# Reordering the expert weight stream of the MoE stage and giving the transposed hidden activations two buffers

A Trainium2 kernel in raw Bass, reviewed for correctness before it was run.

## The reference

~~~python
import math
import jax, jax.numpy as jnp
from jax import lax
import numpy as np
D_MODEL = 1024
BATCH = 1
SEQ = 256
DEPTH = 2
CHUNK = 64
BLOCK = 128
N_META = 16
PAD_FRONT = BLOCK - N_META
HEAD_DIM = 64
SB_WIDTH = D_MODEL // 2
SB_HEADS = SB_WIDTH // HEAD_DIM
RWKV_WIDTH = D_MODEL // 2
RWKV_HEADS = RWKV_WIDTH // HEAD_DIM
DECAY_RANK = max(32, round(1.8 * D_MODEL ** 0.5 / 32) * 32)
AAA_RANK = max(32, round(1.8 * D_MODEL ** 0.5 / 32) * 32)
MV_RANK = max(32, round(1.3 * D_MODEL ** 0.5 / 32) * 32)
GATE_RANK = max(32, round(0.6 * D_MODEL ** 0.8 / 32) * 32)
RWKV_COLS = 3 * RWKV_WIDTH + DECAY_RANK + AAA_RANK + GATE_RANK
RWKV_SPLITS = (RWKV_WIDTH, RWKV_WIDTH + DECAY_RANK, 2 * RWKV_WIDTH + DECAY_RANK,
               3 * RWKV_WIDTH + DECAY_RANK, 3 * RWKV_WIDTH + DECAY_RANK + AAA_RANK)
RWKV_GN_EPS = 64e-5
SWA_Q_HEADS = 8
SWA_KV_HEADS = 2
SWA_GROUPS = SWA_Q_HEADS // SWA_KV_HEADS
SWA_WIDTH = SWA_Q_HEADS * HEAD_DIM
SWA_KV_WIDTH = SWA_KV_HEADS * HEAD_DIM
WINDOW = 128
WINDOW_CHUNKS = WINDOW // CHUNK
N_REL_BUCKETS = 32
REL_MAX_DIST = 128
N_BRANCH = 3
IN_SPLITS = (3 * SB_WIDTH, 3 * SB_WIDTH + RWKV_COLS, 3 * SB_WIDTH + RWKV_COLS + SWA_WIDTH + 2 * SWA_KV_WIDTH)
N_IN = IN_SPLITS[2] + N_BRANCH * D_MODEL
D_FF = (D_MODEL * 7) // 2
N_EXPERTS = 8
TOP_K = 2
N_DENSE = (DEPTH + 1) // 2
N_MOE = DEPTH // 2
N_VRES = DEPTH - 1
RMS_EPS = 1e-6
NEG_INF = -1e30
kernel_name = "hybrid_sb_rwkv7_swa_moe_trunk"
def rms_norm(x, g):
    xf = x.astype(jnp.float32)
    y = xf * lax.rsqrt(jnp.mean(xf * xf, axis=-1, keepdims=True) + RMS_EPS)
    return (y * g.astype(jnp.float32)).astype(x.dtype)
def shift_right(t):
    return jnp.pad(t, ((0, 0), (1, 0), (0, 0)))[:, :-1]
def chunk_id(pos):
    return jnp.where(pos >= BLOCK, 1 + (pos - BLOCK) // CHUNK, 0)
def t5_bucket(n):
    n = jnp.maximum(n, 0)
    max_exact = N_REL_BUCKETS // 2
    nf = jnp.maximum(n, 1).astype(jnp.float32)
    large = max_exact + (jnp.log(nf / max_exact) / math.log(REL_MAX_DIST / max_exact)
                         * (N_REL_BUCKETS - max_exact)).astype(jnp.int32)
    large = jnp.minimum(large, N_REL_BUCKETS - 1)
    return jnp.where(n < max_exact, n, large)
def stick_breaking_attention(q, k, v):
    P = q.shape[1]
    scale = HEAD_DIM ** -0.5
    outs = []
    for b in range(P // BLOCK):
        kl = (b + 1) * BLOCK
        z = jnp.einsum('bihd,bjhd->bhij', q[:, b * BLOCK:kl], k[:, :kl]).astype(jnp.float32) * scale
        tpos = b * BLOCK + jnp.arange(BLOCK)
        spos = jnp.arange(kl)
        mask = (spos[None, :] < tpos[:, None]) & (spos[None, :] >= PAD_FRONT)
        log_rest = jnp.where(mask, jax.nn.log_sigmoid(-z), 0.0)
        after = lax.cumsum(log_rest, axis=3, reverse=True) - log_rest
        attn = jnp.where(mask, jnp.exp(jax.nn.log_sigmoid(z) + after), 0.0)
        outs.append(jnp.einsum('bhij,bjhd->bihd', attn.astype(v.dtype), v[:, :kl]))
    return jnp.concatenate(outs, axis=1)
def rwkv7_recurrence(r, w, k, v, kk, a):
    B, L, H, N = r.shape
    def step(S, inp):
        r_t, w_t, k_t, v_t, kk_t, a_t = inp
        sa = jnp.einsum('bhvk,bhk->bhv', S, -kk_t)
        S = (S * w_t[:, :, None, :] + sa[..., None] * (kk_t * a_t)[:, :, None, :]
             + v_t[..., None] * k_t[:, :, None, :])
        return S, jnp.einsum('bhvk,bhk->bhv', S, r_t)
    xs = tuple(jnp.moveaxis(t, 1, 0) for t in (r, w, k, v, kk, a))
    _, ys = lax.scan(step, jnp.zeros((B, H, N, N), jnp.float32), xs)
    return jnp.moveaxis(ys, 0, 1)
def rwkv7_time_mix(pb, xn, v_first, mu, w0, w2, a0, a2, g2, k_k, k_a, r_k, ln_g, ln_b, vres):
    B, L, _ = pb.shape
    f32 = jnp.float32
    pm = pb + (shift_right(pb) - pb) * mu
    r, xw, k, v, xa, xg = jnp.split(pm, RWKV_SPLITS, axis=-1)
    decay = jnp.exp(-jnp.exp(-jax.nn.softplus(-(w0 + jnp.tanh(xw) @ w2).astype(f32)) - 0.5))
    if vres is not None:
        mu_v, vw1, vw2, vb = vres
        xv = xn + (shift_right(xn) - xn) * mu_v
        v = v + (v_first - v) * jax.nn.sigmoid(vb + (xv @ vw1) @ vw2)
    a = jax.nn.sigmoid(a0 + xa @ a2)
    g = jax.nn.sigmoid(xg) @ g2
    heads = lambda t: t.reshape(B, L, RWKV_HEADS, HEAD_DIM).astype(f32)
    kk = heads(k * k_k)
    kk = kk / jnp.maximum(jnp.sqrt(jnp.sum(kk * kk, axis=-1, keepdims=True)), 1e-12)
    k = k * (1 + (a - 1) * k_a)
    rh, kh, vh, ah = heads(r), heads(k), heads(v), heads(a)
    y = rwkv7_recurrence(rh, heads(decay), kh, vh, kk, ah)
    mean = jnp.mean(y, axis=-1, keepdims=True)
    var = jnp.mean(jnp.square(y - mean), axis=-1, keepdims=True)
    y = ((y - mean) * lax.rsqrt(var + RWKV_GN_EPS)).reshape(B, L, RWKV_WIDTH) * ln_g + ln_b
    bonus = jnp.sum(rh * kh * r_k, axis=-1, keepdims=True) * vh
    y = (y + bonus.reshape(B, L, RWKV_WIDTH)) * g
    return y.astype(pb.dtype), v
def swa_sink_attention(q, k, v, k_meta, v_meta, rel_bias, sinks):
    B, P = q.shape[:2]
    nb = P // BLOCK
    scale = HEAD_DIM ** -0.5
    qb = q.reshape(B, nb, BLOCK, SWA_KV_HEADS, SWA_GROUPS, HEAD_DIM)
    def band(t):
        tp = jnp.pad(t, ((0, 0), (BLOCK, 0), (0, 0), (0, 0))).reshape(B, nb + 1, BLOCK, SWA_KV_HEADS, HEAD_DIM)
        return jnp.concatenate([tp[:, :-1], tp[:, 1:]], axis=2)
    kb, vb = band(k), band(v)
    s_band = jnp.einsum('bnikgd,bnjkd->bnkgij', qb, kb).astype(jnp.float32) * scale
    s_meta = jnp.einsum('bnikgd,bmkd->bnkgim', qb, k_meta).astype(jnp.float32) * scale
    qpos = (jnp.arange(nb) * BLOCK)[:, None] + jnp.arange(BLOCK)[None, :]
    kpos = (jnp.arange(nb) * BLOCK - BLOCK)[:, None] + jnp.arange(2 * BLOCK)[None, :]
    mpos = PAD_FRONT + jnp.arange(N_META)
    dc = chunk_id(qpos)[:, :, None] - chunk_id(kpos)[:, None, :]
    mask = (kpos[:, None, :] >= BLOCK) & (dc >= 0) & (dc < WINDOW_CHUNKS)
    def bias(dist):
        bt = rel_bias[t5_bucket(dist)].reshape(dist.shape + (SWA_KV_HEADS, SWA_GROUPS))
        return jnp.transpose(bt, (0, 3, 4, 1, 2)).astype(jnp.float32)
    s_band = jnp.where(mask[None, :, None, None], s_band + bias(qpos[:, :, None] - kpos[:, None, :])[None], NEG_INF)
    s_meta = s_meta + bias(qpos[:, :, None] - mpos[None, None, :])[None]
    sink = jnp.broadcast_to(sinks.reshape(SWA_KV_HEADS, SWA_GROUPS)[None, None, :, :, None, None].astype(jnp.float32),
                            s_band.shape[:-1] + (1,))
    p = jax.nn.softmax(jnp.concatenate([s_band, s_meta, sink], axis=-1), axis=-1)
    p_band = p[..., :2 * BLOCK].astype(v.dtype)
    p_meta = p[..., 2 * BLOCK:2 * BLOCK + N_META].astype(v.dtype)
    o = (jnp.einsum('bnkgij,bnjkd->bnikgd', p_band, vb)
         + jnp.einsum('bnkgim,bmkd->bnikgd', p_meta, v_meta))
    return o.reshape(B, P, SWA_WIDTH)
def swiglu(x, wg, wu, wd):
    return (jax.nn.silu(x @ wg) * (x @ wu)) @ wd
def moe_swiglu(x, router, wg, wu, wd):
    logits = (x @ router).astype(jnp.float32)
    top_val, top_idx = lax.top_k(logits, TOP_K)
    top_w = jax.nn.softmax(top_val, axis=-1)
    gates = jnp.sum(jax.nn.one_hot(top_idx, N_EXPERTS, dtype=jnp.float32) * top_w[..., None], axis=-2)
    y = jnp.zeros_like(x)
    for e in range(N_EXPERTS):
        y = y + gates[..., e:e + 1].astype(x.dtype) * swiglu(x, wg[e], wu[e], wd[e])
    return y
def setup_inputs(seed: int = 0) -> dict:
    key = jax.random.key(seed)
    ks = iter(jax.random.split(key, 48))
    nrm = lambda shape, s: jax.random.normal(next(ks), shape, jnp.float32) * s
    uni = lambda shape, lo, hi: jax.random.uniform(next(ks), shape, jnp.float32, lo, hi)
    gain = lambda shape: 1.0 + nrm(shape, 0.05)
    D, RW = D_MODEL, RWKV_WIDTH
    return {
        "x": nrm((BATCH, SEQ, D), 1.0),
        "meta_tokens": nrm((N_META, D), 1.0),
        "rel_bias": nrm((N_REL_BUCKETS, SWA_Q_HEADS), 0.5),
        "norm_mix": gain((DEPTH, D)),
        "w_in": nrm((DEPTH, D, N_IN), D ** -0.5),
        "tshift_mu": uni((DEPTH, RWKV_COLS), 0.0, 1.0),
        "rwkv_w0": uni((DEPTH, RW), -6.0, 0.0),
        "rwkv_w2": nrm((DEPTH, DECAY_RANK, RW), 0.5 * DECAY_RANK ** -0.5),
        "rwkv_a0": nrm((DEPTH, RW), 0.5),
        "rwkv_a2": nrm((DEPTH, AAA_RANK, RW), AAA_RANK ** -0.5),
        "rwkv_g2": nrm((DEPTH, GATE_RANK, RW), GATE_RANK ** -0.5),
        "rwkv_k_k": 0.85 + nrm((DEPTH, RW), 0.05),
        "rwkv_k_a": gain((DEPTH, RW)),
        "rwkv_r_k": nrm((DEPTH, RWKV_HEADS, HEAD_DIM), 0.1),
        "rwkv_ln_g": gain((DEPTH, RW)),
        "rwkv_ln_b": nrm((DEPTH, RW), 0.02),
        "vres_mu": uni((N_VRES, D), 0.0, 1.0),
        "vres_w1": nrm((N_VRES, D, MV_RANK), D ** -0.5),
        "vres_w2": nrm((N_VRES, MV_RANK, RW), MV_RANK ** -0.5),
        "vres_b": nrm((N_VRES, RW), 0.1),
        "sinks": nrm((DEPTH, SWA_Q_HEADS), 1.0),
        "w_proj_a": nrm((DEPTH, SB_WIDTH, D), SB_WIDTH ** -0.5),
        "w_proj_b": nrm((DEPTH, RW, D), RW ** -0.5),
        "w_proj_c": nrm((DEPTH, SWA_WIDTH, D), SWA_WIDTH ** -0.5),
        "w_out": nrm((DEPTH, D, D), D ** -0.5),
        "norm_ffn": gain((DEPTH, D)),
        "dense_w_gate": nrm((N_DENSE, D, D_FF), D ** -0.5),
        "dense_w_up": nrm((N_DENSE, D, D_FF), D ** -0.5),
        "dense_w_down": nrm((N_DENSE, D_FF, D), D_FF ** -0.5),
        "moe_router": nrm((N_MOE, D, N_EXPERTS), D ** -0.5),
        "moe_w_gate": nrm((N_MOE, N_EXPERTS, D, D_FF), D ** -0.5),
        "moe_w_up": nrm((N_MOE, N_EXPERTS, D, D_FF), D ** -0.5),
        "moe_w_down": nrm((N_MOE, N_EXPERTS, D_FF, D), D_FF ** -0.5),
        "norm_final": gain((D,)),
    }
def reference(x, meta_tokens, rel_bias, norm_mix, w_in, tshift_mu, rwkv_w0, rwkv_w2, rwkv_a0, rwkv_a2,
              rwkv_g2, rwkv_k_k, rwkv_k_a, rwkv_r_k, rwkv_ln_g, rwkv_ln_b, vres_mu, vres_w1, vres_w2, vres_b,
              sinks, w_proj_a, w_proj_b, w_proj_c, w_out, norm_ffn, dense_w_gate, dense_w_up, dense_w_down,
              moe_router, moe_w_gate, moe_w_up, moe_w_down, norm_final):
    B = x.shape[0]
    h = jnp.concatenate([jnp.broadcast_to(meta_tokens[None].astype(x.dtype), (B, N_META, D_MODEL)), x], axis=1)
    L = h.shape[1]
    pad = lambda t: jnp.pad(t, ((0, 0), (PAD_FRONT, 0), (0, 0), (0, 0)))
    v_first = None
    for i in range(DEPTH):
        xn = rms_norm(h, norm_mix[i])
        proj = xn @ w_in[i]
        pa, pb, pc, pg = jnp.split(proj, IN_SPLITS, axis=-1)
        qa, ka, va = [t.reshape(B, L, SB_HEADS, HEAD_DIM) for t in jnp.split(pa, 3, axis=-1)]
        ya = stick_breaking_attention(pad(qa), pad(ka), pad(va))[:, PAD_FRONT:].reshape(B, L, SB_WIDTH)
        vres = None if i == 0 else (vres_mu[i - 1], vres_w1[i - 1], vres_w2[i - 1], vres_b[i - 1])
        yb, v_b = rwkv7_time_mix(pb, xn, v_first, tshift_mu[i], rwkv_w0[i], rwkv_w2[i], rwkv_a0[i], rwkv_a2[i],
                                 rwkv_g2[i], rwkv_k_k[i], rwkv_k_a[i], rwkv_r_k[i], rwkv_ln_g[i], rwkv_ln_b[i], vres)
        if i == 0:
            v_first = v_b
        qc, kc, vc = jnp.split(pc, (SWA_WIDTH, SWA_WIDTH + SWA_KV_WIDTH), axis=-1)
        qc = qc.reshape(B, L, SWA_Q_HEADS, HEAD_DIM)
        kc = kc.reshape(B, L, SWA_KV_HEADS, HEAD_DIM)
        vc = vc.reshape(B, L, SWA_KV_HEADS, HEAD_DIM)
        yc = swa_sink_attention(pad(qc), pad(kc), pad(vc), kc[:, :N_META], vc[:, :N_META],
                                rel_bias, sinks[i])[:, PAD_FRONT:]
        ga, gb, gc = jnp.split(jax.nn.sigmoid(pg), N_BRANCH, axis=-1)
        merged = ga * (ya @ w_proj_a[i]) + gb * (yb @ w_proj_b[i]) + gc * (yc @ w_proj_c[i])
        h = h + merged @ w_out[i]
        hn = rms_norm(h, norm_ffn[i])
        j = i // 2
        if i % 2 == 0:
            h = h + swiglu(hn, dense_w_gate[j], dense_w_up[j], dense_w_down[j])
        else:
            h = h + moe_swiglu(hn, moe_router[j], moe_w_gate[j], moe_w_up[j], moe_w_down[j])
    return rms_norm(h, norm_final)[:, N_META:]
_drawn_inputs = setup_inputs
def setup_inputs(seed=0):
    import zlib
    import numpy as np
    out = dict(_drawn_inputs(seed))
    spreads = {}
    factors = {'rwkv_ln_b': 7.01, 'vres_b': 2.942, 'sinks': 8.0}
    for name, (base, spread) in spreads.items():
        noise = np.random.default_rng([zlib.crc32(name.encode()), seed]).standard_normal(out[name].shape)
        drawn = base * np.exp(spread * noise) if base else spread * noise
        out[name] = __import__('jax').numpy.asarray(drawn.astype(out[name].dtype))
    for name, factor in factors.items():
        out[name] = (out[name] * factor).astype(out[name].dtype)
    return out
~~~

## The kernel before

This version passed the check below.

Parts that the change does not touch are left out, as marked.

~~~python
from contextlib import ExitStack
import numpy as np
import concourse.bass as bass
from concourse import mybir
F32 = mybir.dt.float32
F32R = mybir.dt.float32r
I32 = mybir.dt.int32
U32 = mybir.dt.uint32
ALU = mybir.AluOpType
ACT = mybir.ActivationFunctionType
AX = mybir.AxisListType
P = 128
D = 1024
KT = D // P
SEQ, META = 256, 16
T = SEQ + META
DEPTH = 2
HD = 64
HALF = D // 2
NP_ = HALF // P
CH = 64
PADC = 48
TP = T + PADC
NCH = TP // CH
NXC = SEQ // CH
FF = 3584
FG = FF // 512
NE = 8
SLOTS = 128
PASSES = -(-SEQ // SLOTS)
N_IN = 7200
COL_R, COL_W, COL_K, COL_V, COL_A, COL_G = 1536, 2048, 2112, 2624, 3136, 3200
COL_CQ, COL_CK, COL_GATE = 3360, 3872, 4128
NBUCKET = 32
LINE = 336
LINE_TOP = T - 1
RING = 3
DENSE_BLOCKS = (range(0, 4), range(4, FG))
EPS = 1e-6
GN_EPS = 64e-5
DECAY_SCALE = -float(np.exp(-0.5))
QS = HD ** -0.5
CONST_COLS = {}
# ... lines 44 to 49 left out
NCONST = _at
PARAM_COLS = {}
# ... lines 52 to 58 left out
NPARAM = _at
PER_LAYER = dict(
# ... lines 61 to 70 left out
def weight_chunks(w_in, w_a, w_b, w_c, w_out, dg, du, dd):
    out = []
    rows = lambda w: w.rearrange("(k p) n -> p k n", p=P)
    for l in range(DEPTH):
# ... lines 75 to 89 left out
        for h in range(2):
            cols(f"E{h}", COL_GATE + 512 * h, 512)
        for b, wp in enumerate((w_a, w_b, w_c)):
            for h in range(2 if b else 0):
                cols(f"G{b}{h}", COL_GATE + D * b + 512 * h, 512)
# ... lines 95 to 104 left out
        if l == 0:
            for block in DENSE_BLOCKS:
                for f in block:
                    for nm, w in (("DG", dg), ("DU", du)):
                        wr = rows(w[0])
                        out.append((l, f"{nm}{f}", "k",
                                    [(slice(0, 4), 0, 512, wr[:, 0:4, 512 * f:512 * f + 512]),
                                     (slice(4, 8), 0, 512, wr[:, 4:8, 512 * f:512 * f + 512])]))
# ... lines 113 to 116 left out
def build_trunk(nc, x, meta, w_in, w_a, w_b, w_c, w_out, dg, du, dd, router, mg, mu_, md, w2, a2, g2, vw1, vw2,
                rel_bias, consts, params, out):
    chunks = weight_chunks(w_in, w_a, w_b, w_c, w_out, dg, du, dd)
    position = {(l, n): i for i, (l, n, _, _) in enumerate(chunks)}
    MOE0 = len(chunks)
    split_half, first_split = {}, {0: None, 1: None, "dense": None}
# ... lines 123 to 130 left out
    BASE = halves
    line = nc.dram_tensor("bias_line", (NE, CH, LINE), F32, kind="Internal").ap()
    with ExitStack() as ctx:
        def sb(name, shape, dt=F32):
            return ctx.enter_context(nc.sbuf_tensor(name, shape, dt))
        sems = {}
        def S(name):
            if name not in sems:
                sems[name] = ctx.enter_context(nc.semaphore(name))
# ... lines 140 to 154 left out
        router_sb = sb("router_sb", [P, KT, NE])
        relb = sb("relb", [NBUCKET, NE])
        lin = sb("lin", [NE, LINE])
        bias0 = sb("bias0", [P, 4, 80])
        biasb = sb("biasb", [P, 4, P])
        biasm = sb("biasm", [P, 3, 4, META])
        biasq = sb("biasq", [64, 2, META])
        at_ya = -(-nc.sbuf_base // 32) * 32
        yA = sb("yA", [P, NP_, T])
        at_yc = -(-nc.sbuf_base // 32) * 32
        yC = sb("yC", [P, NP_, T])
        VF = sb("VF", [P, NP_, TP])
        rstd = sb("rstd", [P, T])
        egc = sb("egc", [P, NP_, NCH])
        state = sb("state", [P, NP_, CH])
        small = sb("small", [P, 64])
        def pinned(name, shape, offset):
            return nc.alloc_sbuf_tensor_at(name, shape, F32R, offset=offset)
        at1 = -(-nc.sbuf_base // 32) * 32
        area1 = sb("area1", [P, 2 * 3 * 2048])
        at2 = -(-nc.sbuf_base // 32) * 32
        area2 = sb("area2", [P, 12544])
        WH = [pinned(f"WH{i}", [P, 2048], at1 + 4 * 2048 * 2 * i) for i in range(3)]
        WL = [pinned(f"WL{i}", [P, 2048], at1 + 4 * 2048 * (2 * i + 1)) for i in range(3)]
        XGH, XGL, HTH, HTL = [pinned(nm, [P, 1024 if i < 2 else 512], at2 + 4 * o)
                              for i, (nm, o) in enumerate((("XGH", 8448), ("XGL", 9472), ("HTH", 10496), ("HTL", 11008)))]
        XL = pinned("XL", [P, KT, T + 1], at_xn)
        YL = [pinned("YL0", [P, NP_, T], at_ya), pinned("YL1", [P, NP_, TP], at2), pinned("YL2", [P, NP_, T], at_yc)]
        ML, XH = pinned("ML", [P, KT, T], at2 + 4 * 4 * TP), pinned("XH", [P, KT, T], at2 + 4 * (4 * TP + 2 * KT * T + 4 * T))
        MH_ = XH
        YH = [pinned(f"YH{b}", [P, NP_, T], at2 + 4 * (4 * TP + 3 * KT * T + 4 * T + b * NP_ * T)) for b in range(3)]
        FXH = pinned("FXH", [P, KT, T], at2)
        FHH, FHL = [pinned(nm, [P, 16, T], at2 + 4 * (KT * T + i * 16 * T)) for i, nm in enumerate(("FHH", "FHL"))]
        PS = ctx.enter_context(nc.psum_tensor("PS", [P, 8, 512], F32))
        def C(name, lo=0, n=None):
            o, w = CONST_COLS[name]
            return cst[:, o + lo:o + (w if n is None else lo + n)]
        def prm_col(l, name, i):
            o, w = PARAM_COLS[name]
            return prm[:, l, o + i:o + i + 1]
        def carve(area, specs):
            got, o = [], 0
            for shape in specs:
                n = int(np.prod(shape))
                v = area[:, o:o + n]
                if len(shape) == 2:
                    v = v.rearrange("p (a b) -> p a b", b=shape[1])
                if len(shape) == 3:
                    v = v.rearrange("p (a b c) -> p a b c", b=shape[1], c=shape[2])
                got.append(v)
# ... lines 205 to 213 left out
        EG = area1[:, area1.shape[1] - KT * T:].rearrange("p (a b) -> p a b", b=T)
        assert area1.shape[1] - KT * T >= 14 * 512 + 28 * CH
        R, K, V, LW, G, AI, KK, DD, GT = carve(area2, [(4, TP)] * 9)
        (PX,) = carve(area2[:, 9 * 4 * TP:], [(3, TP)])
        Y, BN = LW, G
# ... lines 219 to 221 left out
        LWG, SV = G, KK
# ... lines 223 to 226 left out
        STREAM = dict(mm=1, tt=1, t=1, ti=5, ttc=5, lv=5, cp=1, p=5, pw=5, d=5, x=1, xc=1, u=1, uc=1, ubd=1,
# ... lines 228 to 230 left out
        N_TILES = 15
        N_UNITS = (5, 4)
# ... lines 233 to 236 left out
        def link(eng, ins, name):
            n_linked[name] = n_linked.get(name, 0) + 1
            ins.then_inc(S(name), 1)
            eng.wait_ge(S(name), n_linked[name])
        ENGINES = ("pe", "act", "dve")
        stage_no = dict.fromkeys(ENGINES, 0)
        def end_stage(eng, who):
            stage_no[who] += 1
            eng.drain().then_inc(S(f"{who}_stage"), 1)
            for other in ENGINES:
                if other != who:
                    eng.wait_ge(S(f"{other}_stage"), stage_no[who])
        def bc(v, shape, axis):
            return v.unsqueeze(axis).broadcast_to(shape)
        N_SETUP = 10
        block = ctx.enter_context(nc.Block())
        landed_at = []
        total = [0] * RING
        for i, (_, _, kind, _) in enumerate(chunks):
            total[i % RING] += 256 if kind == "q" else 32
            landed_at.append(total[i % RING])
        landed_moe0 = list(total)
        MOE_ORDER = []
        for f in range(FG):
            MOE_ORDER.append(("g", f))
            if f:
                MOE_ORDER.append(("d", f - 1))
            MOE_ORDER.append(("u", f))
        MOE_ORDER.append(("d", FG - 1))
        assert len(MOE_ORDER) % RING == 0
        PER_BUF = len(MOE_ORDER) // RING
        HALVES = 2 * len(MOE_ORDER)
        POOL_COLS = 768
        assert HALVES % 3 == 0
        first_half = {key: 2 * i for i, key in enumerate(MOE_ORDER)}
        def used(n, kind, f, half=1):
            return n * HALVES + (first_half[(kind, f)] + half + 1 + BASE)
        half_chunk = [name for name in split_half for _ in range(2)]
        def after_half(events, l, name, half):
            return events.setdefault(split_half[(l, name)] + half + 2, [])
        def split_stage(work, first, count, events, done=0):
            for g in range(first, first + count + 2):
                if first + done <= g < first + count:
                    work(g)
                for do, *args in events.get(g, []):
                    do(*args)
        def at_half(events, kind, f, half, later):
            events.setdefault(min(first_half[(kind, f)] + half + later, HALVES - 1), [])
            return events[min(first_half[(kind, f)] + half + later, HALVES - 1)]
        def expert_loads(sp, e, n, run, last):
            for i, (kind, f) in enumerate(MOE_ORDER):
                b = (MOE0 + i) % RING
                w = {"g": mg, "u": mu_, "d": md}[kind]
                if kind == "d":
                    src = w[0, e, 512 * f:512 * f + 512, :].rearrange("(k p) n -> p k n", p=P)
                    dst = ring[b][:, :].rearrange("p (k n) -> p k n", k=4)
# ... lines 293 to 319 left out
        def _(sp):
# ... lines 321 to 336 left out
            sp.wait_ge(S("setup_x"), 64)
            for i, (l, name, kind, parts) in enumerate(chunks):
                buf = ring[i % RING]
                if i == RING:
# ... lines 341 to 348 left out
                for a, c0, n, src in parts:
                    if kind == "k":
                        dst = buf[:, :].rearrange("p (k n) -> p k n", k=8)[:, a, c0:c0 + n]
                    elif kind == "w":
                        dst = buf[:, :].rearrange("p (k n) -> p k n", k=4)[:, a, :]
                    elif kind == "c":
                        dst = buf[64 * a:64 * a + 64, :].rearrange("p (k n) -> p k n", k=4)
                    else:
                        dst = buf[:, :].rearrange("p (k j g d) -> p k j g d", k=8, j=4, g=2)[:, :, :, a, :]
                    if kind == "q":
                        for k in range(KT):
                            sp.dma_start(dst[:, k], src[:, k]).then_inc(S(f"landed{i % RING}"), 16)
# ... lines 361 to 368 left out
        def _(pe):
# ... lines 370 to 377 left out
            def k4(buf):
                return buf[:, :].rearrange("p (k n) -> p k n", k=4)
            def three_products(o, lh, ll, rh, rl, first, last):
                pe.matmul(o, lh, rh, start=first, stop=False, skip_group_check=True)
                pe.matmul(o, ll, rh, start=False, stop=False, skip_group_check=True)
                return pe.matmul(o, lh, rl, start=False, stop=last, skip_group_check=True)
            def half_ready(g):
                pe.wait_ge(S("w_lo_dve"), g + 1)
                pe.wait_ge(S("w_lo_pool"), g + 1)
                return WH[g % 3], WL[g % 3]
            def columns_half(l, name, half, bank0, xh, xl, before=None):
                g = split_half[(l, name)] + half
# ... lines 390 to 392 left out
                for dt in range(4):
                    for i in range(4):
                        k, c = 4 * half + i, slice(i * 512 + dt * P, i * 512 + dt * P + P)
                        ins = three_products(PS[:, bank0 + dt, 0:T], wh[:, c], wl[:, c], xh(k), xl(k), k == 0, k == KT - 1)
                ins.then_inc(S("w_used"), 1)
            def rows_half(l, name, half, xh, xl, first, last, before=None, mid=None):
                g = split_half[(l, name)] + half
                wh, wl = half_ready(g)
                for d_ in range(KT):
                    if before:
                        before(d_)
                    for i in range(2):
                        k, c = 2 * half + i, slice(i * D + d_ * P, i * D + d_ * P + P)
                        ins = three_products(PS[:, d_, 0:T], wh[:, c], wl[:, c], xh(k), xl(k), first and i == 0, last and i == 1)
                    if mid and d_ == 3:
                        ins.then_inc(S(mid), 1)
# ... lines 409 to 450 left out
            for l in range(DEPTH):
# ... lines 452 to 641 left out
                for c in range(NCH):
# ... lines 643 to 690 left out
                    def solve(s_):
                        pe.wait_ge(*W("xc", s_, l, c))
                        pe.wait_ge(*W("ttc", s_, l, c, 4))
                        for j, p in enumerate(pairs(s_)):
                            ins = pe.matmul(PS[:, 4 * s_ + 3, j * CH:(j + 1) * CH], TT[:, p, :], Xst[:, p, :], start=True, stop=True)
                        signal(ins, "u", s_)
                    def outputs(s_):
                        pe.wait_ge(*W("uc", s_, l, c))
                        for j, p in enumerate(pairs(s_)):
                            o = PS[:, 4 * s_, j * CH:(j + 1) * CH]
                            pe.matmul(o, BT[:, p, :], Ust[:, p, :], start=True, stop=False, skip_group_check=True)
                            ins = pe.matmul(o, HT[:, p, :], Vst[:, p, :], start=False, stop=True, skip_group_check=True)
                        signal(ins, "s", s_)
                        for j, p in enumerate(pairs(s_)):
                            o = PS[:, 4 * s_ + 1, j * CH:(j + 1) * CH]
                            pe.matmul(o, Sbd[:, p, :], KR[:, 2 * p + 1, :], start=True, stop=False, skip_group_check=True)
# ... lines 707 to 753 left out
                if l == 0:
                    for n, block in enumerate(DENSE_BLOCKS):
                        for f in block:
                            for j, nm in enumerate(("DG", "DU")):
                                for half in range(2):
                                    def before():
                                        if f == 0 and j == 0:
                                            pe.wait_ge(S("fx_lo"), half + 1)
                                        elif half == 0:
                                            if f:
                                                pe.wait_ge(S("f_h" if j else "f_s"), f)
                                            if n and f == block[0]:
                                                pe.wait_ge(S("f_acc"), 2 * n - 1 + j)
                                    columns_half(l, f"{nm}{f}", half, 4 * j, lambda k: FXH[:, k, :], lambda k: XL[:, k, 1:T + 1], before)
                        for f in block:
                            pe.wait_ge(S("f_lo"), f + 1)
# ... lines 770 to 795 left out
            def gather(wait_for):
# ... lines 797 to 801 left out
                ins.then_inc(S("e_xg"), 1)
            def turn_hidden(n, f):
                pe.wait_ge(S("e_h"), n * FG + (f + 1))
                for q in range(4):
                    ins = pe.transpose(PS[:, 6, q * P:(q + 1) * P], MH[:, q * P:(q + 1) * P], C("ident"))
                ins.then_inc(S("e_ht"), 1)
            def half_products(n, j):
                kind, f = MOE_ORDER[j // 2]
                half, s_ = j % 2, (BASE + j) % 3
                if (kind, f, half) == ("g", 1, 0):
                    pe.wait_ge(S("e_free"), n + 1)
                pe.wait_ge(S("w_lo_dve"), n * HALVES + (j + 1 + BASE))
                pe.wait_ge(S("w_lo_pool"), n * HALVES + (j + 1 + BASE))
                if kind in "gu":
                    o = PS[:, 2 * (f % 2) + (kind == "u"), :]
                    for i in range(4):
                        k = 4 * half + i
                        x_, w_ = slice(k * SLOTS, (k + 1) * SLOTS), slice(i * 512, (i + 1) * 512)
                        ins = three_products(o, XGH[:, x_], XGL[:, x_], WH[s_][:, w_], WL[s_][:, w_], k == 0, k == KT - 1)
                else:
                    if half == 0:
                        pe.wait_ge(S("e_htl"), n * FG + (f + 1))
                    for i in range(2):
                        q = 2 * half + i
                        for hf in range(2):
                            x_, w_ = slice(q * P, (q + 1) * P), slice(i * D + hf * 512, i * D + hf * 512 + 512)
                            ins = three_products(PS[:, 4 + hf, :], HTH[:, x_], HTL[:, x_], WH[s_][:, w_], WL[s_][:, w_],
                                                 f == 0 and q == 0, f == FG - 1 and q == 3)
                ins.then_inc(S("w_used"), 1)
            def expert_products(pe, e, n, run, last):
                for j in range(1, HALVES):
                    kind, f = MOE_ORDER[j // 2]
                    half = j % 2
                    half_products(n, j)
                    if kind == "g" and f and half == 0:
                        turn_hidden(n, f - 1)
                    if (kind, f, half) == ("u", 3, 1):
                        pe.wait_ge(S("e_selg"), n + 1)
                        for t in range(2):
                            ins = pe.transpose(PS[:, 7, t * P:(t + 1) * P], SEL[:, 2 + t, :], C("ident"))
                        ins.then_inc(S("e_st"), 1)
                    if (kind, f, half) == ("u", FG - 1, 1):
                        turn_hidden(n, f)
                        gather(n + run + 2)
                pe.wait_ge(S("e_xgl"), n + run + 2)
                if not last:
                    half_products(n + 1, 0)
                pe.wait_ge(S("e_stc"), n + 1)
                pe.wait_ge(S("e_y"), n + 1)
                for k in range(KT):
                    bank = (2, 3, 6, 7)[k // 2]
                    ins = pe.matmul(PS[:, bank, (k % 2) * SEQ:(k % 2 + 1) * SEQ], YE[:, k * P:(k + 1) * P], SELT[:, :],
                                    start=True, stop=True)
                ins.then_inc(S("e_sc"), 1)
            def first_gather(pe, run):
                gather(run * (NE + 1) + 1)
                pe.wait_ge(S("e_xgl"), run * (NE + 1) + 1)
                half_products(run * NE, 0)
            for_all_experts(pe, expert_products, first_gather)
            end_stage(pe, "pe")
            norm(DEPTH, 0)
            pe.wait_ge(S("fin"), 1)
            for t in range(2):
                for q in range(2):
                    for k in range(4):
                        ins = pe.transpose(PS[:, 1 + 2 * t + q, k * P:(k + 1) * P], xn[:, 4 * q + k, 1 + META + t * P:1 + META + (t + 1) * P],
                                           C("ident"))
                    ins.then_inc(S("out_turned"), 1)
        @block.scalar
        def _(act):
# ... lines 872 to 904 left out
            def high_half(g):
# ... lines 906 to 909 left out
                if g >= 3:
                    act.wait_ge(S("w_used"), g - 2)
                act.activation(WH[g % 3][:, :], ring[b][:, 2048 * (g % 2):2048 * (g % 2) + 2048], ACT.Copy).then_inc(S("w_hi"), 1)
            def norm(l, which, fill=()):
                act.activation(SQ[:, :, :], hT[:, :, :], ACT.Square).then_inc(S("sq_done"), 1)
# ... lines 915 to 920 left out
            def copies(l, n0, dsts, scale=1.0, first=0):
                for i, dst in enumerate(dsts):
                    n = n0 + i
                    act.wait_ge(S("proj_done"), at("proj_done", l, n))
# ... lines 925 to 931 left out
            for l in range(DEPTH):
# ... lines 933 to 935 left out
                copies(l, 4, [lambda s, p=p: [(kA[:, p, 0:T], s)] for p in range(4)], 1.0, 4)
                for t, n in enumerate((P, P, T - 2 * P)):
                    act.wait_ge(S("proj_done"), at("proj_done", l, 8 + t))
                    act.activation(vA[0:n, t, :], PS[0:n, t, :], ACT.Copy).then_inc(S("proj_copied"), 1)
# ... lines 940 to 1111 left out
                if l == 0:
                    act.activation(FXH[:, 0:4, :], xn[:, 0:4, 1:T + 1], ACT.Copy).then_inc(S("fx_hi"), 1)
                    act.activation(FXH[:, 4:8, :], xn[:, 4:8, 1:T + 1], ACT.Copy).then_inc(S("fx_hi"), 1)
                    def silu(f):
# ... lines 1116 to 1118 left out
                        act.activation(SF[:, :, :], PS[:, 0:4, 0:T], ACT.Silu).then_inc(S("f_s"), 1)
                    def hidden_high(f):
                        q = 4 * (f % 4)
                        act.wait_ge(S("f_h"), f + 1)
                        act.activation(FHH[:, q:q + 4, :], HF[:, q:q + 4, :], ACT.Copy).then_inc(S("f_hi"), 1)
                    events = {}
                    for f in range(FG):
                        after_half(events, l, f"DG{f}", 1).append((silu, f))
                        after_half(events, l, f"DU{f}", 1).append((hidden_high, f))
                    split_stage(high_half, first_split["dense"], 6 * FG, events, 3)
                    end_stage(act, "act")
            act.wait_ge(S("q_turn"), 1)
            for t in range(2):
                ins = act.activation(hnT[:, t, :].rearrange("p (a b) -> p a b", a=2), PS[:, 1 + 2 * t:3 + 2 * t, :], ACT.Copy)
            a(ins)
            act.wait_ge(S("q_gap"), 1)
            act.activation(MR[:, 176:178], MR[:, 176:178], ACT.Exp).then_inc(S("q_exp"), 1)
            end_stage(act, "act")
            def expert_high(n, j):
                b = (MOE0 + j // 2) % RING
                if j % 2 == 0:
                    act.wait_ge(S(f"landed{b}"), n * (32 * PER_BUF) + (landed_moe0[b] + 32 * (j // 2 // RING + 1)))
                act.wait_ge(S("w_used"), n * HALVES + (j - 2 + BASE))
                act.activation(WH[(BASE + j) % 3][:, :], ring[b][:, 2048 * (j % 2):2048 * (j % 2) + 2048], ACT.Copy).then_inc(S("w_hi"), 1)
            def gathered_high(act, wait_for):
                act.wait_ge(S("e_xg"), wait_for)
                act.activation(XGH[:, :].rearrange("p (a b) -> p a b", a=2), PS[:, 2:4, :], ACT.Copy).then_inc(S("e_xgh"), 1)
            def expert_highs(act, e, n, run, last):
                def gate(f):
                    act.wait_ge(S("w_used"), used(n, "g", f))
                    act.activation(MS[:, :], PS[:, 2 * (f % 2), :], ACT.Silu).then_inc(S("e_s"), 1)
                def hidden_high(f):
                    act.wait_ge(S("e_ht"), n * FG + (f + 1))
                    act.activation(HTH[:, :], PS[:, 6, :], ACT.Copy).then_inc(S("e_hth"), 1)
                def scatter_rows(f):
                    act.wait_ge(S("e_st"), n + 1)
                    act.activation(SELT[:, :], PS[:, 7, 0:SEQ], ACT.Copy).then_inc(S("e_stc"), 1)
                events = {}
                for f in range(FG):
                    at_half(events, "g", f, 1, 2).append((gate, f))
                    at_half(events, "u", f, 1, 3).append((hidden_high, f))
                at_half(events, "u", 3, 1, 4).append((scatter_rows, 3))
                for j in range(3, HALVES):
                    expert_high(n, j)
                    for do, f in events.get(j, []):
                        do(f)
                gathered_high(act, n + run + 2)
                if not last:
                    expert_high(n + 1, 0)
                    expert_high(n + 1, 1)
                act.wait_ge(S("w_used"), used(n, "d", FG - 1))
                act.activation(YE[:, :].rearrange("p (a b) -> p a b", a=2), PS[:, 4:6, :], ACT.Copy).then_inc(S("e_y"), 1)
                if not last:
                    expert_high(n + 1, 2)
            def first_highs(act, run):
                for j in range(3):
                    expert_high(run * NE, j)
                gathered_high(act, run * (NE + 1) + 1)
            for_all_experts(act, expert_highs, first_highs)
            end_stage(act, "act")
            norm(DEPTH, 0)
            for t in range(4):
                act.wait_ge(S("out_turned"), t + 1)
                act.activation(ostage[:, t // 2, 512 * (t % 2):512 * (t % 2) + 512], PS[:, 1 + t, :], ACT.Copy).then_inc(S("out_copied"), 1)
        @block.gpsimd
        def _(pool):
# ... lines 1185 to 1188 left out
            def low_half(g):
                pool.wait_ge(S("w_hi"), g + 1)
                pool.tensor_tensor(WL[g % 3][:, c0:2048], ring[position[half_chunk[g]] % RING][:, 2048 * (g % 2) + c0:2048 * (g % 2) + 2048],
                                   WH[g % 3][:, c0:2048].bitcast(F32), ALU.subtract).then_inc(S("w_lo_pool"), 1)
            for l in range(DEPTH):
                pool.wait_ge(S("r_open"), at("r_open", l, 0))
# ... lines 1195 to 1207 left out
                if l == 0:
                    split_stage(low_half, first_split["dense"], 6 * FG, {})
            def expert_lows(pool, e, n, run, last):
                for j in range(HALVES):
                    i, half = j // 2, j % 2
                    pool.wait_ge(S("w_hi"), n * HALVES + (j + 1 + BASE))
                    pool.tensor_tensor(WL[(BASE + j) % 3][:, c0:2048], ring[(MOE0 + i) % RING][:, 2048 * half + c0:2048 * half + 2048],
                                       WH[(BASE + j) % 3][:, c0:2048].bitcast(F32), ALU.subtract).then_inc(S("w_lo_pool"), 1)
            for_all_experts(pool, expert_lows)
        @block.vector
        def _(dve):
# ... lines 1219 to 1225 left out
            def low_half(g):
                dve.wait_ge(S("w_hi"), g + 1)
                tt(WL[g % 3][:, 0:lows], ring[position[half_chunk[g]] % RING][:, 2048 * (g % 2):2048 * (g % 2) + lows],
                   WH[g % 3][:, 0:lows].bitcast(F32), ALU.subtract).then_inc(S("w_lo_dve"), 1)
            def norm(l, which, gain):
                dve.wait_ge(S("sum_done"), 2 * l + which + 1)
# ... lines 1232 to 1238 left out
            for l in range(DEPTH):
# ... lines 1240 to 1260 left out
                for u in range(5):
# ... lines 1262 to 1281 left out
                    v(tt(mC[0:m, 0:w], mC[0:m, 0:w], prm[0:m, l, o:o + w], ALU.max))
                    tt(mC[0:m, 4:4 + w], prm[0:m, l, o:o + w], mC[0:m, 0:w], ALU.subtract)
                    tt(sv, sv, bc(mC[0:m, 0:w], [m, w, n], 2), ALU.subtract).then_inc(S("c_m"), 1)
                    dve.wait_ge(S("c_e"), at("c_e", l, u))
                    v(dve.tensor_reduce(mC[0:m, 12:12 + w], sv, AX.X, ALU.add))
# ... lines 1287 to 1294 left out
                def mix(X_, rows, mus, sem=None):
                    w = X_.shape[1]
                    d_ = DD[0:rows, 0:w, PADC:TP]
                    v(tt(d_, X_[0:rows, :, PADC - 1:TP - 1], X_[0:rows, :, PADC:TP], ALU.subtract))
                    for i in range(w):
                        ins = dve.scalar_tensor_tensor(X_[0:rows, i, PADC:TP], d_[:, i, :], mus(i)[0:rows], X_[0:rows, i, PADC:TP],
# ... lines 1301 to 1318 left out
                TR = slice(PADC, TP)
# ... lines 1320 to 1349 left out
                v(tt(R[:, :, :], R[:, :, :], DD[:, :, :], ALU.mult))
                tt(LW[:, :, :], LWG[:, :, :], LW[:, :, :], ALU.subtract).then_inc(S("g_done"), 1)
                dve.wait_ge(S("e_done"), at("e_done", l, 1))
                tt(AI[:, :, :], AI[:, :, :], DD[:, :, :], ALU.mult)
# ... lines 1354 to 1417 left out
                end_stage(dve, "dve")
                def operand_low(n, lo, x_, hi):
                    dve.wait_ge(S("x_hi"), 7 * l + n)
                    tt(lo, x_, hi.bitcast(F32), ALU.subtract).then_inc(S("x_lo"), 1)
                low_half(first_split[l])
                low_half(first_split[l] + 1)
# ... lines 1424 to 1443 left out
                def merged_low(h):
                    q = slice(4 * h, 4 * h + 4)
                    dve.wait_ge(S("x_hi"), 7 * l + 6 + h)
                    tt(ML[:, q, :], MG[:, q, :], MH_[:, q, :].bitcast(F32), ALU.subtract).then_inc(S("x_lo"), 1)
                def residual(h):
                    q = slice(4 * h, 4 * h + 4)
# ... lines 1450 to 1463 left out
                if l == 0:
                    for i in range(2):
                        dve.wait_ge(S("fx_hi"), i + 1)
                        q = slice(4 * i, 4 * i + 4)
                        tt(XL[:, q, 1:T + 1], xn[:, q, 1:T + 1], FXH[:, q, :].bitcast(F32), ALU.subtract).then_inc(S("fx_lo"), 1)
                    def hidden(f):
                        dve.wait_ge(S("w_used"), split_half[(0, f"DU{f}")] + 2)
                        dve.wait_ge(S("f_s"), f + 1)
                        q = 4 * (f % 4)
                        tt(HF[:, q:q + 4, :], SF[:, :, :], PS[:, 4:8, 0:T], ALU.mult).then_inc(S("f_h"), 1)
                    def hidden_low(f):
                        q = 4 * (f % 4)
                        dve.wait_ge(S("f_hi"), f + 1)
                        tt(FHL[:, q:q + 4, :], HF[:, q:q + 4, :], FHH[:, q:q + 4, :].bitcast(F32), ALU.subtract).then_inc(S("f_lo"), 1)
                    def down(last, h):
                        q = slice(4 * h, 4 * h + 4)
                        dve.wait_ge(S("w_used"), split_half[(0, f"DD{last}")] + 2)
                        tt(hT[:, q, :], hT[:, q, :], PS[:, q, 0:T], ALU.add).then_inc(S("f_acc"), 1)
                    events = {}
                    for f in range(FG):
                        after_half(events, l, f"DU{f}", 1).append((hidden, f))
                        after_half(events, l, f"DU{f}", 1).append((hidden_low, f))
                    for block in DENSE_BLOCKS:
                        for h in range(2):
                            after_half(events, l, f"DD{block[-1]}", 1).append((down, block[-1], h))
                    split_stage(low_half, first_split["dense"], 6 * FG, events)
                    end_stage(dve, "dve")
            dve.wait_ge(S("q_log"), 1)
# ... lines 1492 to 1497 left out
            for t in range(2):
                v(tt(MR[:, 176 + t:177 + t], MR[:, 113 + 8 * t:114 + 8 * t], MR[:, 112 + 8 * t:113 + 8 * t], ALU.subtract))
            dve.memset(small[:, 63:64], 0.0).then_inc(S("q_gap"), 1)
            dve.wait_ge(S("q_exp"), 1)
# ... lines 1502 to 1528 left out
            def expert_low(n, j):
                half = j % 2
                dve.wait_ge(S("w_hi"), n * HALVES + (j + 1 + BASE))
                tt(WL[(BASE + j) % 3][:, 0:lows], ring[(MOE0 + j // 2) % RING][:, 2048 * half:2048 * half + lows],
                   WH[(BASE + j) % 3][:, 0:lows].bitcast(F32), ALU.subtract).then_inc(S("w_lo_dve"), 1)
            def expert_hidden(dve, e, n, run, last):
                steps = 4
                def link_e(i, ins):
                    v_e(n * steps + (i + 1), ins)
                dve.memset(small[:, 59:60], 0.0).then_inc(S("e_free"), 1)
                link_e(0, dve.tensor_copy(MR[:, 164:166], gates[:, :, bass.ds(e, 1)]))
                link_e(1, dve.tensor_copy(MR[:, 160:162], slots[:, :, bass.ds(e, 1)]))
                for t in range(2):
                    ins = dve.tensor_scalar(SEL[:, 2 + t, :], C("iota", 0, SLOTS), MR[:, 160 + t:161 + t], MR[:, 164 + t:165 + t],
                                            ALU.is_equal, ALU.mult)
                ins.then_inc(S("e_selg"), 1)
                link_e(2, dve.tensor_copy(MR[:, 162:164], slots[:, :, bass.ds(e + 1, 1)]))
                dve.wait_ge(S("e_xg"), n + run + 1)
                select_next(S("e_sel"))
                def hidden(f):
                    dve.wait_ge(S("w_used"), used(n, "u", f))
                    dve.wait_ge(S("e_s"), n * FG + (f + 1))
                    tt(MH[:, :], MS[:, :], PS[:, 2 * (f % 2) + 1, :], ALU.mult).then_inc(S("e_h"), 1)
                def hidden_low(f):
                    dve.wait_ge(S("e_hth"), n * FG + (f + 1))
                    tt(HTL[:, :], PS[:, 6, :], HTH[:, :].bitcast(F32), ALU.subtract).then_inc(S("e_htl"), 1)
                events = {}
                for f in range(FG):
                    at_half(events, "u", f, 1, 2).append((hidden, f))
                    at_half(events, "u", f, 1, 3).append((hidden_low, f))
                for j in range(3, HALVES):
                    expert_low(n, j)
                    for do, f in events.get(j, []):
                        do(f)
                gathered_low(n + run + 2)
                if not last:
                    for j in range(3):
                        expert_low(n + 1, j)
                dve.wait_ge(S("e_sc"), n + 1)
                halves = lambda x_: x_.rearrange("p (a b) n -> p a b n", b=2)
                for i, b in enumerate((2, 6)):
                    o = halves(hT[:, 4 * i:4 * i + 4, META:T])
                    ins = tt(o, o, PS[:, b:b + 2, :].rearrange("p a (b n) -> p a b n", b=2), ALU.add)
                link_e(3, ins)
            def gathered_low(wait_for):
                dve.wait_ge(S("e_xgh"), wait_for)
                tt(XGL[:, :].rearrange("p (a b) -> p a b", a=2), PS[:, 2:4, :], XGH[:, :].bitcast(F32).rearrange("p (a b) -> p a b", a=2),
                   ALU.subtract).then_inc(S("e_xgl"), 1)
            def select_next(sem):
                for t in range(2):
                    ins = dve.tensor_scalar(SEL[:, t, :], C("iota", 0, SLOTS), MR[:, 162 + t:163 + t], None, ALU.is_equal)
                ins.then_inc(sem, 1)
            def first_select(dve, run):
                if not (isinstance(run, int) and run == 0):
# ... lines 1583 to 1595 left out
def constant_array():
# ... lines 1597 to 1626 left out
    put("reset", np.tile((np.arange(TP) % CH != 0)[None], (P, 1)))
    put("iota", np.tile(np.arange(2 * P)[None], (P, 1)))
    put("iota8", np.tile(np.arange(NE)[None], (P, 1)))
# ... lines 1630 to 1662 left out
_PLAIN = ["x", "meta_tokens", "w_in", "w_proj_a", "w_proj_b", "w_proj_c", "w_out", "dense_w_gate", "dense_w_up", "dense_w_down",
          "moe_router", "moe_w_gate", "moe_w_up", "moe_w_down", "rwkv_w2", "rwkv_a2", "rwkv_g2", "vres_w1", "vres_w2", "rel_bias"]
def kernel(**inputs):
# ... lines 1666 to 1671 left out
    for name, a in given:
        arrays[f"in_{name}"] = a
        args.append(nc.dram_tensor(f"in_{name}", a.shape, mybir.dt.from_np(a.dtype), kind="ExternalInput").ap())
    args.append(nc.dram_tensor("out_0", (1, SEQ, D), F32, kind="ExternalOutput").ap())
# ... lines 1676 to 1679 left out
~~~

## The change

The change gives the PE more work between producing a block of 512 hidden columns and needing its transposed high and low halves. Each down chunk but the last now follows the gate and up chunks of the next block, in the order g, u, d, and for every block but the last ScalarE and VectorE split the hidden block two half-chunks later after its up chunk. `HTH` and `HTL` become pairs indexed by `f % 2`, so the last block can be split while the previous down product still reads its own pair. The last transpose and the next expert's gather move behind the first half of the second-to-last down chunk.

~~~diff
--- before.py
+++ after.py
@@ -175,10 +175,10 @@
         at2 = -(-nc.sbuf_base // 32) * 32
         area2 = sb("area2", [P, 12544])
         WH = [pinned(f"WH{i}", [P, 2048], at1 + 4 * 2048 * 2 * i) for i in range(3)]
         WL = [pinned(f"WL{i}", [P, 2048], at1 + 4 * 2048 * (2 * i + 1)) for i in range(3)]
-        XGH, XGL, HTH, HTL = [pinned(nm, [P, 1024 if i < 2 else 512], at2 + 4 * o)
-                              for i, (nm, o) in enumerate((("XGH", 8448), ("XGL", 9472), ("HTH", 10496), ("HTL", 11008)))]
+        XGH, XGL = [pinned(nm, [P, D], at2 + 4 * o) for nm, o in (("XGH", 8448), ("XGL", 9472))]
+        HTH, HTL = [[pinned(f"{nm}{i}", [P, 512], at2 + 4 * (o + 512 * i)) for i in range(2)] for nm, o in (("HTH", 10496), ("HTL", 11520))]
         XL = pinned("XL", [P, KT, T + 1], at_xn)
         YL = [pinned("YL0", [P, NP_, T], at_ya), pinned("YL1", [P, NP_, TP], at2), pinned("YL2", [P, NP_, T], at_yc)]
         ML, XH = pinned("ML", [P, KT, T], at2 + 4 * 4 * TP), pinned("XH", [P, KT, T], at2 + 4 * (4 * TP + 2 * KT * T + 4 * T))
         MH_ = XH
@@ -257,12 +257,11 @@
             landed_at.append(total[i % RING])
         landed_moe0 = list(total)
         MOE_ORDER = []
         for f in range(FG):
-            MOE_ORDER.append(("g", f))
+            MOE_ORDER += [("g", f), ("u", f)]
             if f:
                 MOE_ORDER.append(("d", f - 1))
-            MOE_ORDER.append(("u", f))
         MOE_ORDER.append(("d", FG - 1))
         assert len(MOE_ORDER) % RING == 0
         PER_BUF = len(MOE_ORDER) // RING
         HALVES = 2 * len(MOE_ORDER)
@@ -824,9 +823,9 @@
                     for i in range(2):
                         q = 2 * half + i
                         for hf in range(2):
                             x_, w_ = slice(q * P, (q + 1) * P), slice(i * D + hf * 512, i * D + hf * 512 + 512)
-                            ins = three_products(PS[:, 4 + hf, :], HTH[:, x_], HTL[:, x_], WH[s_][:, w_], WL[s_][:, w_],
+                            ins = three_products(PS[:, 4 + hf, :], HTH[f % 2][:, x_], HTL[f % 2][:, x_], WH[s_][:, w_], WL[s_][:, w_],
                                                  f == 0 and q == 0, f == FG - 1 and q == 3)
                 ins.then_inc(S("w_used"), 1)
             def expert_products(pe, e, n, run, last):
                 for j in range(1, HALVES):
@@ -839,10 +838,10 @@
                         pe.wait_ge(S("e_selg"), n + 1)
                         for t in range(2):
                             ins = pe.transpose(PS[:, 7, t * P:(t + 1) * P], SEL[:, 2 + t, :], C("ident"))
                         ins.then_inc(S("e_st"), 1)
-                    if (kind, f, half) == ("u", FG - 1, 1):
-                        turn_hidden(n, f)
+                    if (kind, f, half) == ("d", FG - 2, 0):
+                        turn_hidden(n, FG - 1)
                         gather(n + run + 2)
                 pe.wait_ge(S("e_xgl"), n + run + 2)
                 if not last:
                     half_products(n + 1, 0)
@@ -1148,16 +1147,16 @@
                     act.wait_ge(S("w_used"), used(n, "g", f))
                     act.activation(MS[:, :], PS[:, 2 * (f % 2), :], ACT.Silu).then_inc(S("e_s"), 1)
                 def hidden_high(f):
                     act.wait_ge(S("e_ht"), n * FG + (f + 1))
-                    act.activation(HTH[:, :], PS[:, 6, :], ACT.Copy).then_inc(S("e_hth"), 1)
+                    act.activation(HTH[f % 2][:, :], PS[:, 6, :], ACT.Copy).then_inc(S("e_hth"), 1)
                 def scatter_rows(f):
                     act.wait_ge(S("e_st"), n + 1)
                     act.activation(SELT[:, :], PS[:, 7, 0:SEQ], ACT.Copy).then_inc(S("e_stc"), 1)
                 events = {}
                 for f in range(FG):
                     at_half(events, "g", f, 1, 2).append((gate, f))
-                    at_half(events, "u", f, 1, 3).append((hidden_high, f))
+                    at_half(events, "u", f, 1, 5 if f < FG - 1 else 3).append((hidden_high, f))
                 at_half(events, "u", 3, 1, 4).append((scatter_rows, 3))
                 for j in range(3, HALVES):
                     expert_high(n, j)
                     for do, f in events.get(j, []):
@@ -1550,13 +1549,13 @@
                     dve.wait_ge(S("e_s"), n * FG + (f + 1))
                     tt(MH[:, :], MS[:, :], PS[:, 2 * (f % 2) + 1, :], ALU.mult).then_inc(S("e_h"), 1)
                 def hidden_low(f):
                     dve.wait_ge(S("e_hth"), n * FG + (f + 1))
-                    tt(HTL[:, :], PS[:, 6, :], HTH[:, :].bitcast(F32), ALU.subtract).then_inc(S("e_htl"), 1)
+                    tt(HTL[f % 2][:, :], PS[:, 6, :], HTH[f % 2][:, :].bitcast(F32), ALU.subtract).then_inc(S("e_htl"), 1)
                 events = {}
                 for f in range(FG):
                     at_half(events, "u", f, 1, 2).append((hidden, f))
-                    at_half(events, "u", f, 1, 3).append((hidden_low, f))
+                    at_half(events, "u", f, 1, 5 if f < FG - 1 else 3).append((hidden_low, f))
                 for j in range(3, HALVES):
                     expert_low(n, j)
                     for do, f in events.get(j, []):
                         do(f)
~~~

## The check

The check is the build for the chip, then a run in the instruction-level simulator with its race detector on. The run must end, and the outputs must be finite and agree with the reference within bounds. The ways it can end:

A. it passes
B. a data race: two accesses to the same memory (SBUF, PSUM or DRAM) that nothing orders, a PSUM bank conflict among them
C. a semaphore race: a wait that different increments can meet, or an increment or clear that is not ordered with a wait and can change what the wait sees
D. deadlock or hang: instructions wait on each other for ever, whether the build finds the cycle, the simulator stops, or the run times out
E. NaN or inf turns up in an output or on the way
F. wrong values: finite, but they differ from the reference by more than the check allows
G. a read of memory that was never written or still holds another tile's data, or an access out of bounds
H. the build refuses the kernel: no space, an operand or instruction that the hardware rules do not allow, or a check of the builder such as low-precision accumulation
I. the chip stops the program with an error

## The review, before the run

**New numbering.** The order is g0 u0 | g1 u1 d0 | … | g6 u6 d5 | d6, which is 21 chunks and 42 halves. For f ≥ 1, g_f is at halves 6f−2 and 6f−1, and u_f is at 6f and 6f+1. d_f starts at 6f+8 for f < 6, and d6 is at 40 and 41. `HALVES % 3`, `PER_BUF`, `first_half` and `used` are unchanged or derived. In the visible code, loads and consumers index the same list.

**Deadlock.**
- The PE runs `turn_hidden(f)` after half 6f+4 (4 for f=0) and needs `e_h`. VectorE's `hidden(f)` runs at step 6f+3 (5 for f=0).
- That step needs `w_hi` for the same half. From the PE, ScalarE's `expert_high(j)` needs only half j−3 used, so every dependency lies behind the PE.
- `hidden_high` and `hidden_low` run at steps 8, 12, 18, 24, 30, 36 and 40. The `e_htl` waits come at PE halves 8, 14, 20, 26, 32, 38 and 40, never earlier.
- Tail: after half 38 the PE waits for `e_h` 7 from VectorE step 39. That step needs `expert_high(39)`, which needs half 36 used. ScalarE step 40 needs half 37, then `e_ht` 7. Step 41 needs half 38. No cycle appears.

**HTH and HTL reuse.**
- `hidden_high(f)` waits for `e_ht`, so it follows half 6f+4. The last reader of that parity, d_{f−2}, ended at 6f−3.
- For f=6 the transpose follows half 38. d5 half 1 at 39 still reads pair 1, while pair 0 is written. d4, the last reader of pair 0, ended at 33. The second buffer is needed exactly here.
- FG is odd, so f=6 and the next expert's f=0 share pair 0. d6 ends at 41, before the next expert's half 4.

**PSUM bank 6.** `turn_hidden(f)` overwrites it after d_{f−1} half 0, which waited on `e_htl`: 6f+2 < 6f+4. For f=6, d5 half 0 is 38 and the transpose follows it. ScalarE and VectorE reads are chained by `e_hth`. The earlier scatter is covered by `e_free` at half 4.

**Banks 0–3.** g_f reuses f−2's bank, and `turn_hidden(f-2)` already waited on `e_h`. The gather writes banks 2 and 3, last read for f=5, after the `e_h` 7 wait.

**Banks 4 and 5.** d0 opens the accumulation and d6 closes it. The evacuation waits for `used(n, "d", FG - 1)`, which is half 41. The next d0 follows `e_y`.

**MS and MH.** `gate(f)` waits for half 6f−1, which the PE issues after waiting for `hidden(f-1)`. `hidden(f)` waits for half 6f+1, after the transpose that reads the old MH.

**XGH and XGL.** The last gate or up half is 37 and the gather follows 38, so `gathered_high` cannot overwrite a live operand.

**Scatter rows.** The `SEL` transposes now follow half 19 and ScalarE copies at step 23. `e_st`, `e_stc` and `e_free` still order bank 7 and SELT.

**Counts.** `e_h`, `e_ht`, `e_hth` and `e_htl` keep seven increments per expert, each from one engine in f order.

**Numerics and types.** Sums into banks 4 and 5 keep their f order, and dtypes are unchanged. In the visible code every use of the pairs is indexed by a Python integer.

**Least trust.** The layout line. HTH takes columns 10496–11520 and HTL 11520–12544, ending exactly at area2's 12544 columns. Columns 11520–12544 lay beyond the old pinned tensors, and some of the carving is not shown. Visible RWKV users reach 12480 and YH2 reaches 12160, but those stages end before the experts start. A tile used only after d6, such as YE, could share the space harmlessly. A tile live through the expert would be corrupted or race. The old packing from 8448 upward suggests that the tail was free.

Chances: A 85%, B 5%, C 1%, D 3%, E 0.5%, F 3.5%, G 0.5%, H 1%, I 0.5%.

Forecast: A

## The result

The version passed the check.

## Which parts matter

Each of these was run through the same check:

- the change without its part at lines 179 to 180 (from `XGH, XGL, HTH, HTL = [pinned(nm, [P, 1024 if i < 2 else 512], at2 + 4 `) of the kernel before: was refused by the build ("IndexError: too many indices for AP: access pattern is 1-dimensional, but 2 were indexed /   line 859, in _: for_all_experts(pe, expert_products, first_gather) /   line 305, in for_all_experts: body(eng, e, e, 0, False)")

## Why

The version passed, so the run found no race, no bank conflict, no hang and no value out of bounds. The reasons below come from the code.

**Second pair, last block.** With the order g, u, d, halves 38 and 39 are d5, and 40 and 41 are d6. The PE turns block 6 after half 38, by `if (kind, f, half) == ("d", FG - 2, 0):`. ScalarE may then write its high half while half 39 still reads block 5's pair. `HTH[f % 2]` sends block 6 to pair 0 and leaves d5 on pair 1. Pair 0 was last read by d4, whose last half is 33, before the transpose in PE order. With one buffer nothing would order ScalarE's write against half 39, which would be a data race (not run).

For blocks 1 to 5 one buffer would have been ordered. d of block f−1 ends at half 6f+3, and block f is turned after half 6f+4.

**Layout.** HTH takes columns 10496 to 11520 and HTL 11520 to 12544, the exact end of `area2`. Starting HTL at its old 11008 would have laid `HTL0` over `HTH1` (not run).

**Bank 6.** For blocks 1 to 5, `turn_hidden(f)` overwrites it after half 6f+4. The PE has by then passed `pe.wait_ge(S("e_htl"), n * FG + (f + 1))` for block f−1, at half 6f+2. For the last block that wait is at half 38, and the transpose follows that half. VectorE's read follows ScalarE's through `e_hth`.

**No hang.** `expert_high(j)` needs half j−3 used. The split of block 0 is at step 8, so it needs half 5. d0 waits for it at half 8. A lag of 8 instead of 5 would place it at step 11, which needs half 8 used, and half 8 waits for that very split: a deadlock (not run).

At the tail, in code order, VectorE does `hidden` of block 6 at step 39. The PE does half 38 and then the transpose that waits for it. From the PE, step 39 needs half 36 used, plus half 37 for the u6 result. Both precede the PE's wait.

The exception `5 if f < FG - 1 else 3` is not what prevents a hang. A lag of 5 would be clamped to step 41, which needs half 38 used, and the PE passes 38 before it waits at 40 (not run).

**Other shared storage.** g1's first half is half 4 in both orders, so the `e_free` wait still precedes the first new write to bank 2. For f ≥ 1, `gate(f)` overwrites MS only after half 6f−1. The PE issues that half after waiting for `hidden(f-1)`. XGH is rewritten only after a gather that follows half 38, and its last readers end at 37.

**Values.** The d chunks stay in f order. Banks 4 and 5 therefore still open at f = 0 and close at f = 6.

**The partial run.** Without the new allocation the build stops with "IndexError: too many indices for AP: access pattern is 1-dimensional, but 2 were indexed". `HTH[f % 2]` then picks a row of a single tensor instead of one of two. This shows that the uses depend on the list. It does not show the race that the second pair prevents, because that version never ran.

**Not settled.** No run tests the single buffer under the new order, the lags or the place of the last transpose separately. No run gives a time, so any gain is unproven.

## On a chip

The pass says nothing about speed, and its race check stands in for bank collisions, which by the Trainium skill's page "PSUM — Partial Sum Buffer" raise a hardware error on the chip instead of being arbitrated. The waits counted above order the accesses to bank 6 by code and not by timing, so the same order should hold there. No chip run is shown.

## The review in hindsight

The forecast was right. The deciding step was renumbering all 42 halves and then checking reuse at the last block: "d5 half 1 at 39 still reads pair 1, while pair 0 is written." That is the one place where the new order needs the second buffer, and the general formula for f < 6 would have hidden it. The tail was also walked engine by engine against the half j−3 rule.

There is one flaw, in the paragraph on least trust. It says that columns 11520–12544 "lay beyond the old pinned tensors", and in the next sentence that YH2 reaches 12160. `YH` is itself pinned, and its third tensor spans columns 11072 to 12160, so the first statement is false as written, though it holds for the old expert-stage tensors. The conclusion does not suffer, since the review points out that those stages end before the experts start.

The remark that the old packing "suggests that the tail was free" was inference. The pass, not that remark, closes it.

## What to carry to other kernels

When a change reorders a software-pipelined stream, renumber every step and recheck each wait and each buffer's last reader with the new numbers, the first and last blocks separately, since their spacing can differ from the middle. When one buffer becomes a list of two, check that every use has the extra index that the new layout ends inside its area, and that it overlaps no tile live at the same time. A build error from leaving out an allocation shows that the parts depend on each other, but not which race the allocation prevents.
